# Hybrid block: causal attention, gated convolution, squared-ReLU MLP and a gated projection

A Trainium2 kernel in Tile, and a series of changes to it. Each change is traced through the code, then its result is given.

The kernel runs one block on 256 tokens with D = 2048: attention and a short convolution with gates, `w_o`, an MLP with squared ReLU, and a final gated projection. Most weights stream through `raw` buffers and are split into high and low float32r parts in eight `hi` and eight `lo` buffers, so that TensorE forms most products from three float32r terms. In the MLP a loop of NU = 72 steps interleaves the `cols` of one weight unit with `make` and `products`, a seven-product scheme whose sums gather in PSUM banks 0 to 6 and are stored when the side changes, while from step 7 `cols` and the transposes share bank 7. Most SBUF values live in one tag, `slot`, with 44 buffers. Tracked dependencies and slot releases order the engines, and from step 2 each engine's wrapped instructions also keep program order.

## The inputs

The reference program's inputs, by name, type and shape:

~~~text
x: float32 [1, 256, 2048]
p: float32 [1, 1, 256, 256]
g_mix: float32 [1, 2048]
w_in: float32 [1, 2048, 10240]
g_q: float32 [1, 128]
g_k: float32 [1, 128]
w_conv: float32 [1, 3, 1024]
w_attn_out: float32 [1, 1024, 2048]
w_conv_out: float32 [1, 1024, 2048]
w_o: float32 [1, 2048, 2048]
g_mlp: float32 [1, 2048]
w_up: float32 [1, 2048, 8192]
w_down: float32 [1, 8192, 2048]
g_ple: float32 [1, 2048]
w_ple_gate: float32 [1, 2048, 2048]
w_ple_proj: float32 [1, 256, 2048]
~~~

## The kernel

This version passes the check below.

~~~python
from contextlib import ExitStack
import concourse.bass as bass
import concourse.tile as tile
from concourse import mybir
from concourse.masks import make_causal_mask, make_identity
from concourse._compat import with_exitstack
F32 = mybir.dt.float32
F32R = mybir.dt.float32r
BF16 = mybir.dt.bfloat16
AF = mybir.ActivationFunctionType
ALU = mybir.AluOpType
AX = mybir.AxisListType
PSUM = bass.MemoryType.PSUM
N_SLOT = 44
N_PART = 8
P = 128
S = 256
D = 2048
NT = S // P
HEADS = 8
HD = 128
CW = 512
KU = 4
UNIT = 2048
HALF = UNIT // 2
EPS = 1e-6
SCALE = HD ** -0.5
MASKED = -3.0e38
G_MIX, G_MLP, G_PLE, G_Q, G_K, W_CONV = 0, 16, 32, 48, 49, 50
N_VEC = W_CONV + 24
@with_exitstack
def hybrid_block_kernel(ctx: ExitStack, tc: tile.TileContext, ins: dict, out: bass.AP):
    nc = tc.nc
    const = ctx.enter_context(tc.tile_pool(name="const", bufs=1))
    wp = ctx.enter_context(tc.tile_pool(name="wp", bufs=N_PART))
    bp = ctx.enter_context(tc.tile_pool(name="bp", bufs=N_SLOT))
    sm = ctx.enter_context(tc.tile_pool(name="sm", bufs=2))
    pp = ctx.enter_context(tc.tile_pool(name="pp", bufs=1, space=PSUM))
    dram = ctx.enter_context(tc.tile_pool(name="dram", bufs=1, space=bass.MemoryType.DRAM))
    def slot(shape, dtype, name):
        return bp.tile(shape, dtype, tag="slot", name=name)
    banks = {"acc": [0, 1, 2, 3, 4, 5], "tr": [6, 7]}
    def psum(kind, shape, name):
        i = banks[kind].pop(0)
        banks[kind].append(i)
        return pp.tile(shape, F32, tag=f"b{i}", name=name)
    def bank(name):
        return psum("acc", [P, CW], name)
    ordered = [False]
    last_split = {}
    def behind(ins):
        prev = last_split[ins.ins.engine]
        order = mybir.DependencyInfo(mybir.DependencyClass.NoSync, mybir.DependencyReason.DATA)
        tc.add_manual_dep(ins.ins, prev, order, reason="behind")
    def inorder(ins):
        return tc.keep_in_program_order(ins) if ordered[0] else ins
    def act(*args, **kw):
        return inorder(nc.scalar.activation(*args, **kw))
    def mm(*args, **kw):
        return inorder(nc.tensor.matmul(*args, **kw))
    ordered_loads = [True]
    def load(*args):
        dma = nc.sync.dma_start(*args)
        return tc.keep_in_program_order(dma) if ordered[0] or ordered_loads[0] else dma
    class vec_ops:
        def __getattr__(self, name):
            return lambda *args, **kw: inorder(getattr(nc.vector, name)(*args, **kw))
    dve = vec_ops()
    vec = const.tile([P, N_VEC], F32, name="vec")
    nc.scalar.dma_start(vec, ins["vec"])
    zero = const.tile([P, CW], BF16, name="zero")
    dve.memset(zero, 0.0)
    idle = psum("tr", [P, CW], "idle")
    for _ in range(9):
        mm(idle, zero[:, :P], zero, start=True, stop=True)
    half = const.tile([P, 8], F32, name="half")
    dve.memset(half, -0.5)
    warm = const.tile([P, 8], F32, name="warm")
    act(warm, half, AF.Copy)
    ident = const.tile([P, P], F32, name="ident")
    make_identity(nc, ident)
    ones = const.tile([P, P], F32, name="ones")
    nc.gpsimd.memset(ones, 1.0)
    mask = slot([P, 3, P], F32, "mask")
    make_causal_mask(nc, mask[:, 0, :], MASKED)
    nc.gpsimd.memset(mask[:, 1, :], 0.0)
    make_causal_mask(nc, mask[:, 2, :], MASKED)
    def col(i):
        return vec[:, i:i + 1]
    def rsqrt_mean(dst, sumsq, n, k):
        dve.tensor_scalar(dst, sumsq, 1.0 / n, EPS, op0=ALU.mult, op1=ALU.add)
        nc.gpsimd.tensor_tensor(dst, dst, half[:, :k], op=ALU.pow)
    def high(hi, src):
        act(hi, src, AF.Copy)
    def low(lo, src, hi):
        dve.tensor_sub(lo, src, hi.bitcast(F32))
    def split(hi, lo, src, gain=None):
        if gain is None:
            pair = act(hi, src, AF.Copy), dve.tensor_sub(lo, src, hi.bitcast(F32))
            last_split.update((i.ins.engine, i.ins.name) for i in pair)
        else:
            act(hi, src, AF.Copy, scale=gain)
            dve.scalar_tensor_tensor(lo, src, gain, hi.bitcast(F32), op0=ALU.mult, op1=ALU.subtract)
    def xsplit(xs, k, src, gain=None, room=None):
        x = slot([P, 2, S], F32R, "x") if room is None else room
        split(x[:, 0, :], x[:, 1, :], src, gain)
        xs[k] = x
    pending = []
    def run_pending(n):
        for _ in range(min(n, len(pending))):
            pending.pop(0)()
    def split_half(raw, step=HALF, between=None):
        hi = wp.tile([P, HALF], F32R, tag="hi", name="w_hi")
        lo = wp.tile([P, HALF], F32R, tag="lo", name="w_lo")
        for i in range(0, HALF, step):
            if between:
                between(i // step)
            split(hi[:, i:i + step], lo[:, i:i + step], raw[:, i:i + step])
        return hi, lo
    def load_unit(w):
        raw = wp.tile([P, UNIT], F32, tag="raw", name="raw", bufs=4)
        load(raw, w)
        return [split_half(raw[:, h * HALF:(h + 1) * HALF]) for h in range(2)]
    def load_half(w):
        raw = wp.tile([P, HALF], F32, tag="raw", name="raw", bufs=4)
        load(raw, w)
        return split_half(raw)
    def load_rows(w):
        raw = wp.tile([P, UNIT], F32, tag="raw", name="raw", bufs=4)
        load(raw.rearrange("p (n f) -> p n f", n=4), w.rearrange("n p f -> p n f"))
        src = raw.rearrange("p (n k m) -> p k n m", n=4, k=KU)
        halves = []
        for h in range(2):
            hi = wp.tile([P, HALF], F32R, tag="hi", name="w_hi")
            lo = wp.tile([P, HALF], F32R, tag="lo", name="w_lo")
            view = [t.rearrange("p (k n m) -> p k n m", n=4, k=2) for t in (hi, lo)]
            for j in range(2):
                split(view[0][:, j], view[1][:, j], src[:, 2 * h + j])
            halves.append((hi, lo))
        return halves
    def rows(units, xs, name, pops=1):
        nu = len(units)
        ps = [bank(f"ps_{name}_{t}") for t in range(NT)]
        for u, unit in enumerate(units):
            wt = unit()
            for j in range(KU):
                k = KU * u + j
                hi, lo = (p[:, (j % 2) * CW:(j % 2 + 1) * CW] for p in wt[j // 2])
                for t in range(NT):
                    xh, xl = (xs[k][:, i, t * P:(t + 1) * P] for i in range(2))
                    mm(ps[t], xh, hi, start=k == 0, stop=False)
                    mm(ps[t], xh, lo, start=False, stop=False)
                    mm(ps[t], xl, hi, start=False, stop=k == KU * nu - 1)
            run_pending(pops)
        return ps
    def qkv(c, loader=load_unit):
        return [lambda u=u: loader(ins["w_qkv"][c, u]) for u in range(4)]
    def tiles(wname, n, us=range(4)):
        w = ins[wname]
        return [lambda u=u: load_rows(w[n:n + 4, :, u * CW:(u + 1) * CW]) for u in us]
    def tile_of(wt, part, i):
        return wt[i // 8][part][:, (i % 8) * P:(i % 8 + 1) * P]
    def cols(wt, xs, name, at=0, nk=16, flush=None, ps=None):
        ps = bank(f"ps_{name}") if ps is None else ps
        def high(k):
            mm(ps, tile_of(wt, 0, at + k), xs[k].rearrange("p a s -> p (a s)"), start=k == 0, stop=k == nk - 1)
        for k in range(nk - 1):
            if k == flush:
                run_pending(len(pending))
            high(k)
        for k in range(nk):
            mm(ps[:, S:], tile_of(wt, 1, at + k), xs[k][:, 0, :], start=False, stop=False)
        high(nk - 1)
        return ps
    def summed(wt, xs, name, at=0, nk=16):
        ps = bank(f"ps_{name}")
        for k in range(nk):
            for part, i in ((0, 0), (0, 1), (1, 0)):
                mm(ps[:, :S], tile_of(wt, part, at + k), xs[k][:, i, :], start=(k, part, i) == (0, 0, 0), stop=k == nk - 1 and part == 1)
        return ps
    def total(dst, ps):
        act(dst, ps[:, S:], AF.Copy)
        dve.tensor_add(dst, ps[:, :S], dst)
    def temp(name):
        return sm.tile([P, S], F32, tag="temp", name=name, bufs=10)
    def square_sum(ss, i, src):
        if i == 0:
            act(ss, src, AF.Square)
        else:
            sq = slot([P, 2, S], F32, "sq")
            act(sq, src, AF.Square)
            dve.tensor_add(ss, ss, sq)
    def rstd_columns(ss, name, n=2):
        ps = psum("tr", [P, NT], f"ps_ss_{name}")
        for t in range(NT):
            for i in range(n):
                mm(ps[:, t:t + 1], ss[:, i, t * P:(t + 1) * P], ones[:, 0:1], start=i == 0, stop=i == n - 1)
        rstd = const.tile([P, NT], F32, name=f"rstd_{name}")
        rsqrt_mean(rstd, ps, D, NT)
        return rstd
    def one_part(ss):
        dve.tensor_add(ss[:, 0, :], ss[:, 0, :], ss[:, 1, :])
    def rstd_diag(rstd, name):
        diag = slot([P, NT, P], F32, f"diag_{name}")
        for t in range(NT):
            dve.tensor_scalar_mul(diag[:, t, :], ident, rstd[:, t:t + 1])
        return diag
    def rstd_rows(diag, name, tag="rstd_row"):
        ps = psum("tr", [P, S], f"ps_rstd_{name}")
        mm(ps, ones, diag.rearrange("p t s -> p (t s)"), start=True, stop=True)
        row = const.tile([P, S], F32, tag=tag, name=f"rstd_row_{name}")
        act(row, ps, AF.Copy)
        return row
    xT, st0, xraw = {}, {}, {}
    ss0 = slot([P, 2, S], F32, "ss0")
    def load_x(u, k=None):
        if u not in xraw:
            xraw[u] = slot([P, 2, S], F32, f"x_{u}")
        src = ins["xT"][u].rearrange("p (k s) -> p k s", s=S)
        if k is None:
            load(xraw[u], src)
        else:
            load(xraw[u][:, k, :], src[:, k, :])
    def first_chunks(chunks, names):
        ps = [[bank(f"ps_{name}_{t}") for t in range(NT)] for name in names]
        wt, raw = {}, {}
        ordered[0] = True
        def load_w(k, c):
            raw[k, c] = slot([P, CW], F32, "raw_first")
            load(raw[k, c], ins["w_qkv"][chunks[c], k // KU][:, k % KU * CW:(k % KU + 1) * CW])
        def product(c, k):
            hi, lo = (p[:, k % 2 * CW:(k % 2 + 1) * CW] for p in wt[c, k // 2])
            for i, w in ((0, hi), (0, lo), (1, hi)):
                for t in range(NT):
                    mm(ps[c][t], xT[k][:, i, t * P:(t + 1) * P], w, start=k == 0 and (i, w) == (0, hi), stop=k == 15 and i == 1)
        def parts(c, k):
            if k % 2 == 0:
                wt[c, k // 2] = tuple(wp.tile([P, HALF], F32R, tag=n, name=f"w_{n}") for n in ("hi", "lo"))
            return [p[:, k % 2 * CW:(k % 2 + 1) * CW] for p in wt[c, k // 2]]
        def load_k(k):
            if k == 0:
                load_w(0, 0)
                load_x(0, 0)
                load_w(0, 1)
                load_w(0, 2)
                load_x(0, 1)
            elif k < 16:
                for c in range(3):
                    load_w(k, c)
                if k % 2 == 1 and k < 15:
                    load_x(k // 2 + 1)
        for k in range(4):
            load_k(k)
        for k in range(16):
            load_k(k + 4)
            src, gain = xraw[k // 2][:, k % 2, :], col(G_MIX + k)
            x = xT[k] = slot([P, 2, S], F32R, "x")
            w = [parts(c, k) for c in range(3)]
            if k < 4:
                high(w[0][0], raw[k, 0])
                dve.tensor_scalar(x[:, 0, :], src, gain, None, op0=ALU.mult)
                low(w[0][1], raw[k, 0], w[0][0])
                dve.scalar_tensor_tensor(x[:, 1, :], src, gain, x[:, 0, :].bitcast(F32), op0=ALU.mult, op1=ALU.subtract)
            else:
                split(x[:, 0, :], x[:, 1, :], src, gain)
            for c in range(k < 4, 3):
                split(w[c][0], w[c][1], raw[k, c])
            if k % 2 == 1:
                square_sum(ss0, k // 2, xraw[k // 2])
            if k == 12:
                st0["gains"] = rstd_diag(vec[:, G_Q:G_Q + 2], "gains")
            if k < 12:
                for c in range(3):
                    product(c, k)
        for c in range(3):
            for k in range(12, 16):
                product(c, k)
            if c == 0:
                st0["col"] = rstd_columns(ss0, "mix")
                gains = rstd_rows(st0["gains"], "gains", "gains")
                st0["gains"] = gains.rearrange("p (i d) -> p i d", d=HD)
        ordered[0] = False
        return ps
    qs, ks, vs = {}, {}, {}
    def tokens(ps, name):
        parts = []
        for t in range(NT):
            raw = slot([P, CW], F32, f"{name}_{t}")
            act(raw, ps[t], AF.Copy, scale=st0["col"][:, t:t + 1])
            parts.append(raw)
        return parts
    def qk_evac(ps, name):
        parts = tokens(ps, name)
        ssq = sm.tile([P, NT, 4], F32, tag="ssqh", name=f"ssq_{name}")
        for t in range(NT):
            junk = sm.tile([P, HD], F32, tag="junk", name="junk", bufs=1)
            for h in range(4):
                act(junk, parts[t][:, h * HD:(h + 1) * HD], AF.Square, accum_out=ssq[:, t, h:h + 1])
        rinv = sm.tile([P, NT, 4, 1], F32, tag="rinvh", name=f"rinv_{name}")
        rsqrt_mean(rinv.rearrange("p t h o -> p (t h o)"), ssq.rearrange("p t h -> p (t h)"), HD, NT * 4)
        for t in range(NT):
            for h in range(4):
                x = parts[t][:, h * HD:(h + 1) * HD]
                dve.scalar_tensor_tensor(x, x, rinv[:, t, h, :], st0["gains"][:, name[0] == "k", :], op0=ALU.mult, op1=ALU.mult)
        rows_out = turned_room(f"turned_{name}")
        for t in range(NT):
            turn_out(rows_out[t * P:(t + 1) * P, :], parts[t])
        return rows_out
    def turn_out(dst, src, room=None):
        blocks = slot(src.shape, F32, "blocks") if room is None else room
        dve.transpose(blocks, src)
        nc.gpsimd.dma_start(dst, blocks if len(dst.shape) == 2 else blocks.rearrange("t (h c) -> t h c", c=S))
    def turn_in(dst, src):
        blocks = src.rearrange("(a i) (n b j) -> b i n a j", i=32, b=4, j=32)
        for b in range(4):
            nc.gpsimd.dma_start(dst[b * 32:(b + 1) * 32].rearrange("i n (a j) -> i n a j", j=32), blocks[b])
    def turned_room(name, tokens=S, columns=CW):
        return dram.tile([tokens, columns], F32, name=name)
    attnT, heads = {}, {}
    def head(h):
        c = h // 4
        o = (h % 4) * HD
        st = {}
        def fetch():
            st["qk"] = slot([P, 2, S], F32, f"qkT_{h}")
            for i, src in enumerate((qs[c], ks[c])):
                turn_in(st["qk"][:, i:i + 1, :], src[:, o:o + HD])
        def scores():
            if h % 4 < 3:
                heads[h + 1][0]()
            qk = st["qk"]
            ps = psum("tr", [P, 3, P], f"ps_s_{h}")
            mm(ps[:, 0, :], qk[:, 0, :P], qk[:, 1, :P], start=True, stop=True)
            mm(ps[:, 1:3, :], qk[:, 0, P:], qk[:, 1, :], start=True, stop=True)
            s = slot([P, 3, P], F32, f"s_{h}")
            dve.scalar_tensor_tensor(s, ps, SCALE, mask, op0=ALU.mult, op1=ALU.add)
            nmax = sm.tile([P, NT], F32, tag="nmax", name=f"nmax_{h}")
            den = sm.tile([P, NT], F32, tag="den", name=f"den_{h}")
            for t, part in enumerate((s[:, 0, :], s[:, 1:3, :].rearrange("p a b -> p (a b)"))):
                dve.tensor_reduce(nmax[:, t:t + 1], part, axis=AX.X, op=ALU.max, negate=True)
                act(part, part, AF.Exp, bias=nmax[:, t:t + 1], accum_out=den[:, t:t + 1])
            dve.reciprocal(den, den)
            dve.tensor_scalar_mul(s[:, 0, :], s[:, 0, :], den[:, 0:1])
            dve.tensor_scalar_mul(s[:, 1:3, :], s[:, 1:3, :], den[:, 1:2])
            out = turned_room(f"turned_p_{h}", P, 3 * P)
            turn_out(out, s.rearrange("p a b -> p (a b)"))
            st["pT"] = slot([P, 3, P], F32, f"pT_{h}")
            turn_in(st["pT"], out)
        def values():
            pT = st["pT"]
            ps = psum("tr", [P, S], f"ps_o_{h}")
            mm(ps, vs[c][0][:, o:o + HD], pT[:, 0:2, :], start=True, stop=False)
            mm(ps[:, P:], vs[c][1][:, o:o + HD], pT[:, 2, :], start=False, stop=True)
            xsplit(attnT, h, ps)
        heads[h] = fetch, scores, values
    for c in range(2):
        if c == 0:
            ps_q, ps_k, ps_v = first_chunks((0, 2, 4), ("q0", "k0", "v0"))
            qs[c], ks[c] = qk_evac(ps_q, "q0"), qk_evac(ps_k, "k0")
            vs[c] = tokens(ps_v, "v0")
        else:
            ps_q = rows(qkv(1), xT, "q1")
            ordered_loads[0] = False
            qs[c] = qk_evac(ps_q, "q1")
            ks[c] = qk_evac(rows(qkv(3), xT, "k1"), "k1")
            vs[c] = tokens(rows(qkv(5), xT, "v1"), "v1")
        for h in range(4 * c, 4 * c + 4):
            head(h)
        heads[4 * c][0]()
        none = lambda: None
        if c == 0:
            pending.extend((none,) * 6 + (heads[0][1], none, none, none, heads[0][2], heads[1][1]))
            pending.extend((heads[2][1], none, none, heads[3][1], heads[1][2], none))
        else:
            for h in range(4, 8):
                pending.extend((heads[h][1], heads[h - 2][2], none))
            pending.extend((heads[6][2], lambda: conv(0), lambda: conv(1), heads[7][2], lambda: conv(2), lambda: conv(3)))
    convT, turned_c = {}, {}
    def conv(j):
        u, cb = (t[:, j % 2, :] for t in turned_c[j // 2])
        y = temp("y")
        behind(act(y, u, AF.Copy, scale=col(W_CONV + 16 + j)))
        for d, w in ((1, 8), (2, 0)):
            behind(dve.scalar_tensor_tensor(y[:, d:], u[:, :S - d], col(W_CONV + w + j), y[:, d:], op0=ALU.mult, op1=ALU.add))
        behind(dve.tensor_mul(y, y, cb))
        xsplit(convT, j, y)
    def turned_tiles(parts, name, room=None):
        out = dram.tile([2, S, S], F32, name=f"turned_{name}")
        for t in range(NT):
            turn_out(out[:, t * P:(t + 1) * P, :].rearrange("h t c -> t h c"), parts[t])
        halves = []
        for i in range(2):
            halves.append(slot([P, 2, S], F32, f"{name}_{i}") if room is None else room[:, 2 * i:2 * i + 2, :])
            turn_in(halves[i], out[i])
        return halves
    for q in range(2):
        u = tokens(rows(tiles("w_in", 8 + 4 * q), xT, f"cc_{q}"), f"u_{q}")
        ps = rows(tiles("w_in", 16 + 4 * q), xT, f"cx_{q}")
        for t in range(NT):
            dve.scalar_tensor_tensor(u[t], ps[t], st0["col"][:, t:t + 1], u[t], op0=ALU.mult, op1=ALU.mult)
        u = turned_tiles(u, f"uT_{q}", wp.tile([P, 4, S], F32, tag="t", name="uT", bufs=2))
        cb = tokens(rows(tiles("w_in", 4 * q), xT, f"cb_{q}"), f"cb_{q}")
        for i, pair in enumerate(zip(u, turned_tiles(cb, f"cbT_{q}"))):
            turned_c[2 * q + i] = pair
    pending.extend([none] * 10)
    for j in range(4, 8):
        pending.extend((lambda j=j: conv(j), none))
    def transposed(n, src, done):
        ps = psum("tr", [P, 2, S], f"tr_{n}")
        for i in range(2):
            o = (n + i) % 4 * P
            for t in range(NT):
                nc.tensor.transpose(ps[:, i, t * P:(t + 1) * P], src[t][:, o:o + P], ident)
        done(n, ps)
    mT, m_raw = {}, {}
    def split_m(n, src):
        room = wp.tile([P, 2, 2, S], F32R, tag="t", name="x_m", bufs=2) if n < 4 else None
        for i in range(2):
            xsplit(mT, n + i, src[i], room=None if room is None else room[:, i])
    def fetch_m(n, src):
        m_raw[n] = [temp(f"m_{n + i}") for i in range(2)]
        for i in range(2):
            o = (n + i) % 4 * P
            turn_in(m_raw[n][i].unsqueeze(1), src[:, o:o + P])
    for c in range(4):
        gates = []
        for i in range(2):
            ps = rows(tiles("w_in", 24 + 16 * i + 4 * c), xT, f"g{i}_{c}", pops=2)
            g = [slot([P, CW], F32, f"g{i}_{c}_{t}") for t in range(NT)]
            for t in range(NT):
                act(g[t], ps[t], AF.Sigmoid, scale=st0["col"][:, t:t + 1])
            gates.append(g)
        run_pending(len(pending))
        for i, xs in enumerate((attnT, convT)):
            ps = rows(tiles("w_branch", 4 * c, range(2 * i, 2 * i + 2)), xs, f"y{i}_{c}")
            for t in range(NT):
                dve.tensor_mul(gates[i][t], ps[t], gates[i][t])
        for t in range(NT):
            dve.tensor_add(gates[0][t], gates[0][t], gates[1][t])
        if c < 3:
            rows_out = turned_room(f"turned_m_{c}")
            for t in range(NT):
                turn_out(rows_out[t * P:(t + 1) * P, :], gates[0][t], gates[1][t])
            for n in (4 * c, 4 * c + 2):
                fetch_m(n, rows_out)
                pending.extend([lambda: None] * 3 + [lambda n=n: split_m(n, m_raw[n])])
        else:
            for n in (4 * c, 4 * c + 2):
                pending.append(lambda n=n, m=gates[0]: transposed(n, m, lambda n, ps: split_m(n, [ps[:, i, :] for i in range(2)])))
    r = {}
    def add_to_r(n, src):
        dst = r[n // 2][:, n % 2, :]
        for i in range(2):
            dve.tensor_add(dst, src[:, i * S:(i + 1) * S], dst)
    for u in range(8):
        r[u] = slot([P, 2, S], F32, f"r_{u}")
        load(r[u], ins["xT"][u].rearrange("p (k s) -> p k s", s=S))
    hT = {}
    ss1 = slot([P, 2, S], F32, "ss1")
    r_kept = [dram.tile([P, 2, S], F32, tag=f"r{u}", name=f"r_kept_{u}") for u in range(8)]
    for n in range(16):
        add_to_r(n, cols(load_unit(ins["w_o"][n]), mT, f"o_{n}", flush=12))
        xsplit(hT, n, r[n // 2][:, n % 2, :], col(G_MLP + n))
        if n % 2 == 1:
            square_sum(ss1, n // 2, r[n // 2])
            if n == 15:
                one_part(ss1)
            nc.gpsimd.dma_start(r_kept[n // 2], r[n // 2])
    LEAD = 6
    N_GROUP, GROUP = 6, 4
    N_BOTH = N_GROUP * GROUP
    hP = {}
    uT, u_raw, wS, sums, wU, evac = {}, {}, {}, {}, {}, {}
    banks["acc"], banks["tr"] = [4, 5, 6], [2, 3]
    prod = {}
    units = [("up", i) for i in range(64)] + [("dn", (3, n)) for n in range(8, 16)]
    NU = len(units)
    units += [("pg", (n, n + 1, h)) for h in (1, 0) for n in range(0, LEAD, 2)]
    gates = {}
    items = []
    for i in range(N_GROUP):
        for side in ((0, 1), (1, 0))[i % 2]:
            items += [(side, j) for j in range(GROUP * i, GROUP * (i + 1))]
    items += [(0, j) for j in range(N_BOTH, 32)]
    first_of, last_of, seen, run = set(), set(), set(), []
    for a, b in zip([None] + items, items):
        if a is None or a[0] != b[0]:
            first_of.add(b)
            if a:
                last_of.add(a)
    FIRST = 5
    HALVED = {(0, 0), (0, 9)}
    staged = {g: [] for g in range(-2, NU + 4)}
    g = FIRST
    for a in items:
        assert g >= 2 * a[1] + 3
        for xs in ((0, 1), (2, 3)) if a in HALVED or a[1] >= N_BOTH else ((0, 1, 2, 3),):
            staged[g] = [(a, x) for x in xs]
            g += 1
    assert g == NU - 1
    def gate_part(n, wt, ks, first):
        ps = gates[n]
        def high_part(k):
            mm(ps, wt[0][:, k % 8 * P:(k % 8 + 1) * P], hP[k].rearrange("p a s -> p (a s)"), start=first and k == ks[0], stop=not first and k == ks[-1])
        last = 2 if first else 1
        for k in ks[:-last]:
            high_part(k)
        for k in ks:
            mm(ps[:, S:], wt[1][:, k % 8 * P:(k % 8 + 1) * P], hP[k][:, 0, :], start=False, stop=False)
        for k in ks[-last:]:
            high_part(k)
    def load_raw(g):
        if g < len(units) and g not in wU:
            kind, i = units[g]
            wU[g] = [wp.tile([P, UNIT], F32, tag="raw", name="raw", bufs=4)]
            if kind == "pg":
                for k, n in enumerate(i[:2]):
                    load(wU[g][0][:, k * HALF:(k + 1) * HALF], ins["w_ple_gate"][n][:, i[2] * HALF:(i[2] + 1) * HALF])
            else:
                load(wU[g][0], ins["w_up"][i] if kind == "up" else ins["w_down"][16 * i[0] + i[1]])
    def half_tiles(name):
        return tuple(wp.tile([P, HALF], F32R, tag=t, name=f"{name}_{t}") for t in ("hi", "lo"))
    def unit_half(g, h):
        if g >= len(units):
            return (lambda: None,) * 2
        raw = wU[g][0][:, h * HALF:(h + 1) * HALF]
        hi, lo = half_tiles("w")
        wU[g].append((hi, lo))
        return lambda: high(hi, raw), lambda: low(lo, raw, hi)
    LAST = len(items) - 8
    NATIVE = set(items[LAST:-4]) | {items[-1]}
    ADDED = {items[n] for n in range(GROUP, LAST) if (n - GROUP) % (2 * GROUP) in (0, 4, 6)} | set(items[LAST:])
    def pair_part(a, n, d):
        side, j = a
        n += 16 * (j // 8) + 8 * side
        k = 2 * (j % 8) + d
        return ins["w_down"][n:n + 4, :, k * P:(k + 1) * P].rearrange("n p m -> p n m")
    BLOCKS = ((0, 0), (4, 1), (4, 0), (0, 1))
    def load_pair(a):
        raw = wp.tile([P, 4, CW], F32, tag="raw", name="raw_s", bufs=4)
        wS[a]["raw"] = raw
        for i, block in enumerate(BLOCKS):
            if i != 2 or a not in ADDED:
                load(raw[:, i, :].rearrange("p (n m) -> p n m", n=4), pair_part(a, *block))
        if a in ADDED:
            nc.gpsimd.dma_start(wS[a]["t13"], raw[:, 0:2, :], accum_op=ALU.add)
    def load_added(a):
        wS[a] = {}
        if a in ADDED:
            t = wS[a]["t13"] = wp.tile([P, 2, CW], F32, tag="t", name="t13", bufs=2)
            for i in range(2):
                load(t[:, i, :].rearrange("p (n m) -> p n m", n=4), pair_part(a, *BLOCKS[2]))
    def sum_u(j):
        a11, a12, a21, a22 = (u_raw[2 * j + k][:, t * P:(t + 1) * P] for t in range(2) for k in range(2))
        s = slot([P, 4, P], F32, "s_raw")
        dve.tensor_sub(s[:, 0, :], a21, a22)
        dve.tensor_sub(s[:, 2, :], s[:, 0, :], a11)
        dve.tensor_sub(s[:, 1, :], a11, a21)
        dve.tensor_add(s[:, 3, :], a12, s[:, 2, :])
        return s
    def evacuated(ps, name, scale=None):
        st = slot([P, CW], F32, name)
        if scale is None:
            act(st, ps, AF.Copy)
        else:
            act(st, ps, AF.Copy, scale=scale)
        return st
    def keep(w, names, hi, lo):
        for i, name in enumerate(names):
            w[name] = hi[:, i * CW:(i + 1) * CW], lo[:, i * CW:(i + 1) * CW]
    def make(a, xs, evacuate, work):
        w, j = wS[a], a[1]
        raw = w["raw"]
        flat, halves = "p a f -> p (a f)", "p (a f) -> p a f"
        fresh = None
        if 0 in xs:
            if j not in sums:
                fresh = sum_u(j)
                sums[j] = tuple(slot([P, 4, P], F32R, f"s_{i}") for i in range(2))
            sh, sl = sums[j]
            for i, name in enumerate(("S1", "S3", "S2", "S4")):
                w[name] = sh[:, i, :], sl[:, i, :]
            if a in NATIVE:
                w["S1"], w["S3"] = fresh[:, 0, :], fresh[:, 1, :]
                fresh, sh, sl = (t[:, 2:, :] for t in (fresh, sh, sl))
            hi, lo = half_tiles("b")
            keep(w, ("B11", "B22"), hi, lo)
            src = raw[:, 0:2, :].rearrange(flat)
            high(hi, src)
            evacuate()
            if fresh is not None:
                high(sh, fresh)
            low(lo, src, hi)
            if a in ADDED:
                t13 = w["t13"]
            else:
                t13 = raw[:, 0:3:2, :]
                dve.tensor_add(t13, raw[:, 0:2, :], raw[:, 2:3, :].to_broadcast([P, 2, CW]))
            w["raw13"] = t13
        if 2 in xs:
            b21 = w["B21"] = tuple(slot([P, CW], F32R, f"b21_{n}") for n in range(2))
            high(b21[0], raw[:, 3, :])
            evacuate()
            out_turned()
            fill()
            dve.tensor_add(raw[:, 1, :], raw[:, 1, :], w["raw13"][:, 0, :])
            if 0 in xs:
                low(b21[1], raw[:, 3, :], b21[0])
                dve.tensor_add(raw[:, 3, :], raw[:, 1, :], raw[:, 3, :])
                raw24 = raw[:, 1:4:2, :]
            else:
                dve.tensor_add(raw[:, 2, :], raw[:, 1, :], raw[:, 3, :])
                low(b21[1], raw[:, 3, :], b21[0])
                raw24 = raw[:, 1:3, :]
                work()
        if 0 in xs:
            if fresh is not None:
                low(sl, fresh, sh)
            if 2 not in xs:
                work()
            out_turned()
            if a in NATIVE:
                w["T1"], w["T3"] = w["raw13"][:, 0, :], w["raw13"][:, 1, :]
                fill()
            else:
                t13 = half_tiles("t13")
                keep(w, ("T1", "T3"), *t13)
                view = [t.rearrange(halves, a=2) for t in t13]
                high(view[0], w["raw13"])
                fill()
                low(view[1], w["raw13"], view[0])
        if 2 in xs:
            t24 = half_tiles("t24")
            keep(w, ("T2", "T4"), *t24)
            view = [t.rearrange(halves, a=2) for t in t24]
            high(view[0], raw24)
            fill()
            low(view[1], raw24, view[0])
    PRODUCTS = ((("P1", "A11", "B11", 0, 3), ("P3", "S4", "B22", 0, 3)),
                (("P5", "S1", "T1", 0, 3), ("P7", "S3", "T3", 0, 2)),
                (("P7", "S3", "T3", 2, 3), ("P2", "A12", "B21", 0, 3)),
                (("P6", "S2", "T2", 0, 3), ("P4", "A22", "T4", 0, 3)))
    NAMES = ("P1", "P3", "P5", "P7", "P2", "P6", "P4")
    def products(a, x):
        j = a[1]
        for name, left, b, n0, n1 in PRODUCTS[x]:
            if a in first_of and n0 == 0:
                prod[name] = pp.tile([P, CW], F32, tag=f"b{int(name[1]) - 1}", name=name)
            if left[0] == "A":
                at = slice((int(left[1]) - 1) * P, int(left[1]) * P)
                k = 2 * j + int(left[2]) - 1
                xs = [uT[k][:, h, at] if k in uT else first_half(k)[:, h, :] for h in range(2)]
            else:
                xs = wS[a][left]
            if a in NATIVE and b in ("T1", "T3"):
                if n0 == 0:
                    mm(prod[name], xs, wS[a][b], start=a in first_of, stop=a in last_of or a == items[-1])
                continue
            for n in range(n0, n1):
                mm(prod[name], xs[n == 2], wS[a][b][n == 1], start=a in first_of and n == 0, stop=(a in last_of or a == items[-1]) and n == 2)
    parts = {(side, name): dram.tile([P, CW], F32, tag=f"part_{side}_{name}", name=f"part_{side}_{name}") for side in range(2) for name in NAMES}
    stored = set()
    def store(side, name):
        st = evacuated(prod[name], "part")
        how = {"accum_op": ALU.add} if (side, name) in stored else {}
        stored.add((side, name))
        nc.gpsimd.dma_start(parts[side, name], st, **how)
    def scaled(dst, src, by, other, how=ALU.add):
        dve.scalar_tensor_tensor(dst, src, by, other, op0=ALU.mult, op1=how)
    jobs, turns_due = [], []
    def fetch_part(side, h):
        tiles = {}
        for names in (("P2", "P4"), ("P3", "P5"), ("P1", "z"), ("P7", "P6")):
            t = slot([P, 2, S], F32, "part_in")
            for i, name in enumerate(names):
                tiles[name] = t[:, i, :]
                if name != "z":
                    load(tiles[name], parts[side, name][:, h * S:(h + 1) * S])
        p1, p2, p3, p4, p5, p6, p7, z = (tiles[n] for n in ("P1", "P2", "P3", "P4", "P5", "P6", "P7", "z"))
        def first():
            act(z, p1, AF.Copy, scale=up0)
            act(p1, p1, AF.Copy, scale=up1)
        jobs.extend((
            first,
            lambda: scaled(p7, p7, up1, p1),
            lambda: scaled(p2, p2, up0, z),
            lambda: scaled(p7, p6, up1, p7),
            lambda: scaled(z, p5, up0, z, ALU.subtract),
            lambda: scaled(p4, p4, up1, p7),
            lambda: (scaled(p3, p3, up0, z), turns_due.append((4 * side + h, (p2, p4)))),
            lambda: scaled(p5, p5, up1, p7, ALU.subtract),
            lambda: (scaled(p3, p6, down0, p3), turns_due.append((4 * side + 2 + h, (p3, p5)))),
        ))
    def turn_part(u, src):
        ps = bank("ps_part").rearrange("p (i s) -> p i s", i=2)
        for i in range(2):
            for t in range(NT):
                inorder(nc.tensor.transpose(ps[:, i, t * P:(t + 1) * P], src[t][:, i * P:(i + 1) * P], ident))
        def out():
            st = slot([P, 2, S], F32, "part_out")
            act(st, ps, AF.Copy)
            nc.gpsimd.dma_start(r_kept[u], st, accum_op=ALU.add)
        turned_out.append(out)
    filling, turned_out = [], []
    def out_turned():
        while turned_out:
            turned_out.pop(0)()
    def fill(n=1):
        for _ in range(min(n, len(filling))):
            filling.pop(0)()
    firsts = {}
    def first_half(k):
        return firsts[k // 4][:, k % 4 // 2]
    def up_sum(k, st):
        a = u_raw[k] = temp("a")
        dve.tensor_add(a, st[:, :S], st[:, S:])
    def up_parts(k):
        if k in uT:
            return uT[k], u_raw[k]
        return first_half(k), u_raw[k][:, :P]
    def up_high(k):
        act(u_raw[k], u_raw[k], AF.Relu)
        fill()
        act(u_raw[k], u_raw[k], AF.Square)
        fill()
        if k % 2 or k >= 2 * N_BOTH:
            uT[k] = slot([P, 2, S], F32R, "x")
        elif k % 4 == 0:
            firsts[k // 4] = slot([P, 2, 2, P], F32R, "x_first")
        x, src = up_parts(k)
        high(x[:, 0, :], src)
    def up_low(k):
        x, src = up_parts(k)
        low(x[:, 1, :], src, x[:, 0, :])
    def enter_high(n):
        hP[n] = slot([P, 2, S], F32R, "x")
        act(hP[n][:, 0, :], r[n // 2][:, n % 2, :], AF.Copy, scale=col(G_PLE + n))
    def enter_low(n):
        x = hP[n]
        dve.scalar_tensor_tensor(x[:, 1, :], r[n // 2][:, n % 2, :], col(G_PLE + n), x[:, 0, :].bitcast(F32), op0=ALU.mult, op1=ALU.subtract)
    squares = {}
    def square(u):
        squares[u] = slot([P, 2, S], F32, "sq") if squares else ss2
        act(squares[u], r[u], AF.Square)
    def add_square(u):
        if squares[u] is not ss2:
            dve.tensor_add(ss2, ss2, squares[u])
    def dn_done(q, n, st):
        y = temp("y_dn")
        dve.tensor_add(y, st[:, :S], st[:, S:])
        dve.tensor_mul(y, y, row1)
        to = r[n // 2][:, n % 2, :]
        if n < 12:
            nc.gpsimd.dma_start(to, y, accum_op=ALU.add)
        else:
            dve.tensor_add(to, to, y)
    def load_r(u):
        r[u] = slot([P, 2, S], F32, f"r_{u}")
        nc.gpsimd.dma_start(r[u], r_kept[u])
    fetching = {53: (1, 0), 56: (1, 1), 59: (0, 0), 62: (0, 1)}
    for g in range(2):
        load_raw(g)
        for h in range(2):
            for work in unit_half(g, h):
                work()
    load_raw(2)
    made = 4
    ended = None
    for g in range(NU):
        kind, i = units[g]
        ordered[0] = g > 1
        if g in (5, 7):
            banks["acc"] = [7, 5] if g == 5 else [7]
        reach = 1 if FIRST <= g < NU - 8 else 2
        for n in range(g + 2, g + reach + 2):
            load_raw(n)
        for a, x in staged[g + 1]:
            if x == 0:
                load_pair(a)
        for a, x in staged[g + 2]:
            if x == 0:
                load_added(a)
        if g in fetching:
            fetch_part(*fetching[g])
        for u in {NU - 8: (4, 5, 6, 7), NU - 4: (0, 1), NU - 3: (2, 3)}.get(g, ()):
            load_r(u)
        if g == NU - 3:
            ss2 = slot([P, 2, S], F32, "ss2")
        if g == NU - 2:
            praw = slot([P, 2, S], F32, "p")
            load(praw, ins["pT"].rearrange("p (k s) -> p k s", s=S))
        xs = hT if kind == "up" else {k: uT[16 * i[0] + k] for k in range(16)}
        ps = cols(wU[g][1:], xs, f"{kind}_{g}")
        ending = any(a in last_of for a, _ in staged[g - 1])
        carried = len(filling)
        if ending:
            assert not filling
            for a, x in staged[g - 1]:
                products(a, x)
        if g == 0:
            rstd1 = rstd_columns(ss1, "mlp", 1)
            scales = const.tile([P, 2 * NT], F32, name="scales")
            dve.tensor_mul(scales[:, :NT], rstd1, rstd1)
            dve.tensor_scalar_mul(scales[:, NT:], scales[:, :NT], -1.0)
            up0, up1, down0, down1 = (scales[:, t:t + 1] for t in range(2 * NT))
        if g == 1:
            row1 = rstd_rows(rstd_diag(scales, "mlp"), "mlp")
        done = [n for n in range(g) if n in evac] if g > 1 else []
        ups = [units[n][1] for n in done if units[n][0] == "up"]
        for k in ups:
            up_sum(k, evac.pop(done.pop(0)))
        halves = []
        while made < 2 * (g + reach) + 2 - (g == NU - 8):
            load_raw(made // 2)
            halves.append((made // 2, made % 2))
            made += 1
        for h in halves:
            on_act, on_dve = unit_half(*h)
            on_act()
            fill()
            on_dve()
        for k in ups:
            up_high(k)
        for k in ups:
            up_low(k)
        for n in done:
            dn_done(*units[n][1], evac.pop(n))
        taken = []
        queue = [] if ending else list(staged[g - 1])
        def take():
            if taken:
                return
            taken.append(evacuated(ps, kind))
            if ending:
                side = staged[g - 1][0][0][0]
                filling.extend(lambda name=name: store(side, name) for name in NAMES)
            if due and queue:
                products(*queue.pop(0))
                turn_part(*due.pop(0))
        due = [turns_due.pop(0)] if turns_due and queue else []
        def run_jobs():
            for _ in range(min(3, len(jobs))):
                jobs.pop(0)()
        fill(carried)
        if staged[g]:
            make(staged[g][0][0], [x for _, x in staged[g]], take, run_jobs)
        take()
        out_turned()
        if g == NU - 1:
            p1 = [evacuated(prod["P1"], "p1", by) for by in (up0, up1)]
            d, e = (slot([P, CW], F32, n) for n in "de")
            scaled(d, prod["P5"], up0, p1[0], ALU.subtract)
            scaled(e, prod["P3"], up0, d)
            f = slot([P, CW], F32, "f")
            scaled(f, prod["P7"], up1, p1[1])
        entering = {NU - 3: (8, 9), NU - 2: (10, 11, 12), NU - 1: (13, 14)}.get(g, ())
        for n in entering:
            enter_high(n)
            if n % 2 == 1:
                square(n // 2)
        for n in entering:
            enter_low(n)
        evac[g] = taken[0]
        if kind == "up" and i == 63:
            up_sum(i, evac.pop(g))
            up_high(i)
            up_low(i)
        for a, x in queue:
            products(a, x)
        assert not due
    assert not jobs and not turns_due
    half_of = {(n, h): (NU + n // 2 + (1 - h) * LEAD // 2, n % 2) for n in range(LEAD) for h in range(2)}
    def half_gate(n, h):
        g, i = half_of[n, h]
        if h == 1:
            gates[n] = bank(f"ps_pg_{n}")
        gate_part(n, wU[g][1 + i], range(8 * h, 8 * h + 8), h == 1)
    def prepare(n, h):
        g, i = half_of[n, h]
        if i == 0 and g not in wU:
            load_raw(g)
        return unit_half(g, i)
    def split_gate(n, h):
        for work in prepare(n, h):
            work()
    turned = {}
    def turn(n, m):
        transposed(n, m, lambda n, ps: turned.update({n // 2: ps}))
    def end_r(u):
        dve.tensor_add(r[u], turned[u], r[u])
        for n in (2 * u, 2 * u + 1):
            enter_high(n)
        square(u)
    def enter(u):
        for n in (2 * u, 2 * u + 1):
            enter_low(n)
    load_raw(NU + 3)
    banks["acc"], banks["tr"] = [7, 5, 1, 3, 4, 2], [0, 6]
    c11, u3, c12, c21, c22 = (slot([P, CW], F32, n) for n in ("c11", "u3", "c12", "c21", "c22"))
    scaled(c11, prod["P2"], up0, p1[0])
    scaled(u3, prod["P6"], up1, f)
    scaled(c21, prod["P4"], up1, u3)
    dn_done(3, 15, evac.pop(NU - 1))
    enter_high(15)
    square(7)
    enter_low(15)
    scaled(c12, prod["P6"], down0, e)
    scaled(c22, prod["P5"], up1, u3, ALU.subtract)
    half_gate(0, 1)
    low_part = {}
    def gate_high(n, h):
        do, low_part[n, h] = prepare(n, h)
        do()
    gate_high(4, 1)
    turns = ((0, (c11, c21)), (2, (c11, c21)), (4, (c12, c22)), (6, (c12, c22)))
    weights = ((4, 1), (5, 1), (0, 0), (1, 0), (2, 0))
    for u in range(4):
        turn(*turns[u])
        end_r(u)
        gate_high(*weights[u + 1])
        low_part[weights[u]]()
        enter(u)
        add_square((5, 6, 7, 0)[u])
        half_gate(u + 1, 1)
    half_gate(5, 1)
    for u in (1, 2, 3):
        add_square(u)
    one_part(ss2)
    low_part[2, 0]()
    pT = {}
    for k in range(2):
        xsplit(pT, k, praw[:, k, :])
    for n in range(2):
        half_gate(n, 0)
        if n == 0:
            rstd2 = rstd_columns(ss2, "ple", 1)
            split_gate(3, 0)
    ordered[0] = False
    def finish(n, gate, proj):
        y = temp(f"o_{n}")
        if n < 15:
            total(y, gate)
            dve.tensor_mul(y, y, row2)
        else:
            dve.tensor_mul(y, gate[:, :S], row2)
        act(y, y, AF.Sigmoid)
        if n < 15:
            z = temp(f"proj_{n}")
            if n < 4:
                dve.tensor_add(z, proj[:, :S], proj[:, S:])
            else:
                total(z, proj)
        else:
            z = proj[:, :S]
        dve.tensor_mul(y, z, y)
        dve.tensor_add(y, y, r[n // 2][:, n % 2, :])
        load(out[n * P:(n + 1) * P, :], y)
    ready, projs = [], {}
    for n in range(16):
        if n == 0:
            wproj = load_half(ins["w_ple_proj"][0])
            for m in range(4):
                projs[m] = evacuated(cols([wproj], pT, f"proj_{m}", at=2 * m, nk=2, ps=psum("tr", [P, CW], f"ps_proj_{m}")), "proj")
        elif n % 4 == 0:
            wproj = load_half(ins["w_ple_proj"][n // 4])
        if n < LEAD:
            if n >= 2:
                if n >= 4:
                    split_gate(n, 0)
                half_gate(n, 0)
            gate = gates[n]
        else:
            gate = (cols if n < 15 else summed)(load_unit(ins["w_ple_gate"][n]), hP, f"pg_{n}")
        if n < 4:
            proj = projs[n]
        else:
            proj = (cols if n < 15 else summed)([wproj], pT, f"proj_{n}", at=2 * (n % 4), nk=2)
        ready.append((n, gate, proj))
        if n == 0:
            continue
        if n == 1:
            row2 = rstd_rows(rstd_diag(rstd2, "ple"), "ple")
        for args in ready:
            finish(*args)
        ready = []
def _chunks(w):
    import numpy as _np
    k, n = w.shape
    w = w.reshape(k // (KU * P), KU, P, n // CW, CW).transpose(3, 0, 2, 1, 4)
    return _np.ascontiguousarray(w).reshape(n // CW, k // (KU * P), P, UNIT)
def _tiles(w):
    import numpy as _np
    k, n = w.shape
    w = w.reshape(k // D, 16, P, n // P, P).transpose(0, 3, 2, 1, 4)
    return _np.ascontiguousarray(w).reshape(-1, P, UNIT)
def kernel(**inputs):
    import numpy as _np
    import concourse.bacc as _bacc
    from concourse.bass_utils import run_bass_kernel_spmd as _run
    a = {k: _np.asarray(v) for k, v in inputs.items()}
    def pairs(v):
        t = v.T.reshape(-1, 2, P, S).transpose(0, 2, 1, 3)
        return _np.ascontiguousarray(t).reshape(-1, P, 2 * S)
    lay = {"xT": pairs(a["x"][0]), "pT": pairs(a["p"][0, 0])[0]}
    rows = [a[k][0].reshape(-1, P) for k in ("g_mix", "g_mlp", "g_ple", "g_q", "g_k", "w_conv")]
    lay["vec"] = _np.ascontiguousarray(_np.concatenate(rows, axis=0).T)
    w_in = a["w_in"][0]
    lay["w_qkv"] = _chunks(w_in[:, :3 * HEADS * HD])
    lay["w_in"] = _tiles(w_in[:, 3 * HEADS * HD:])
    lay["w_branch"] = _tiles(_np.concatenate([a["w_attn_out"][0], a["w_conv_out"][0]], axis=0))
    for k in ("w_o", "w_up", "w_down", "w_ple_gate"):
        lay[k] = _tiles(a[k][0])
    w = a["w_ple_proj"][0].reshape(2, P, 4, 4, P).transpose(2, 1, 3, 0, 4)
    lay["w_ple_proj"] = _np.ascontiguousarray(w).reshape(4, P, HALF)
    nc = _bacc.Bacc("TRN2", target_bir_lowering=False, num_devices=1)
    ins = {
        k: nc.dram_tensor(f"in_{k}_dram", v.shape, mybir.dt.from_np(v.dtype), kind="ExternalInput").ap()
        for k, v in lay.items()
    }
    out = nc.dram_tensor("out_dram", (D, S), F32, kind="ExternalOutput").ap()
    with tile.TileContext(nc) as tc:
        hybrid_block_kernel(tc, ins, out)
    r = _run(nc, [{f"in_{k}_dram": v for k, v in lay.items()}], core_ids=[0])
    return _np.ascontiguousarray(r.results[0]["out_dram"].T).reshape(1, S, D)
~~~

## The check

Each version is built for the chip and then run in the instruction-level simulator with its race detector on. The run must end, and the outputs must be finite and agree with the reference within bounds. A version can fail by a data race (a PSUM bank conflict among them), a semaphore race, a deadlock, NaN or inf, wrong values, a read of memory that it has not written, or a refusal by the build. The simulator fills memory that was never written with NaN and refuses most reads of bytes that still belong to an earlier tile. Tile gives a tile its slot at its first write; tiles of one tag take their slots in the order in which the code first writes them, while other ready work may be reordered; a deadlock over slots is found when the kernel is built.

## Change 1, to the kernel above

~~~diff
--- before.py
+++ after.py
@@ -528,7 +528,7 @@
         wU[g].append((hi, lo))
         return lambda: high(hi, raw), lambda: low(lo, raw, hi)
     LAST = len(items) - 8
-    NATIVE = set(items[LAST:-4]) | {items[-1]}
+    NATIVE = set(items[LAST:])
     ADDED = {items[n] for n in range(GROUP, LAST) if (n - GROUP) % (2 * GROUP) in (0, 4, 6)} | set(items[LAST:])
     def pair_part(a, n, d):
         side, j = a
@@ -757,14 +757,14 @@
     def load_r(u):
         r[u] = slot([P, 2, S], F32, f"r_{u}")
         nc.gpsimd.dma_start(r[u], r_kept[u])
-    fetching = {53: (1, 0), 56: (1, 1), 59: (0, 0), 62: (0, 1)}
+    fetching = {NU - 18: (1, 0), NU - 16: (1, 1), NU - 14: (0, 0), NU - 12: (0, 1)}
     for g in range(2):
         load_raw(g)
         for h in range(2):
             for work in unit_half(g, h):
                 work()
     load_raw(2)
-    made = 4
+    made = 1
     ended = None
     for g in range(NU):
         kind, i = units[g]
@@ -810,10 +810,10 @@
         for k in ups:
             up_sum(k, evac.pop(done.pop(0)))
         halves = []
-        while made < 2 * (g + reach) + 2 - (g == NU - 8):
-            load_raw(made // 2)
-            halves.append((made // 2, made % 2))
+        while made < g + reach:
             made += 1
+            load_raw(made)
+            halves += [(made, 0), (made, 1)]
         for h in halves:
             on_act, on_dve = unit_half(*h)
             on_act()
@@ -851,9 +851,7 @@
             d, e = (slot([P, CW], F32, n) for n in "de")
             scaled(d, prod["P5"], up0, p1[0], ALU.subtract)
             scaled(e, prod["P3"], up0, d)
-            f = slot([P, CW], F32, "f")
-            scaled(f, prod["P7"], up1, p1[1])
-        entering = {NU - 3: (8, 9), NU - 2: (10, 11, 12), NU - 1: (13, 14)}.get(g, ())
+        entering = {NU - 2: (8, 9), NU - 1: (10, 11, 12, 13, 14)}.get(g, ())
         for n in entering:
             enter_high(n)
             if n % 2 == 1:
@@ -896,7 +894,8 @@
             enter_low(n)
     load_raw(NU + 3)
     banks["acc"], banks["tr"] = [7, 5, 1, 3, 4, 2], [0, 6]
-    c11, u3, c12, c21, c22 = (slot([P, CW], F32, n) for n in ("c11", "u3", "c12", "c21", "c22"))
+    f, c11, u3, c12, c21, c22 = (slot([P, CW], F32, n) for n in ("f", "c11", "u3", "c12", "c21", "c22"))
+    scaled(f, prod["P7"], up1, p1[1])
     scaled(c11, prod["P2"], up0, p1[0])
     scaled(u3, prod["P6"], up1, f)
     scaled(c21, prod["P4"], up1, u3)
~~~

It makes all of the last eight items `NATIVE`, respaces `fetching`, prepares weights by whole units, enters `hP` 8 to 12 later, and computes `f` after the loop. Two things are to be checked: whether the 44 `slot` buffers suffice with the new `fetch_part` steps and the longer-held `s_raw` tiles, and whether the eight `hi`/`lo` buffers suffice when `g == NU - 8` prepares two whole units.

`fetch_part` takes four `part_in` tiles and queues nine `jobs`. `run_jobs` runs three a step, from step 55 on, since `make` calls `work()` only for items split over two steps. The four sets' jobs therefore run at 55–57, 58–60, 61–63 and 64–66, while the sets are fetched at 54, 56, 58 and 60.

At step 60 the slots hold 16 `hT` tiles, `uT[48]` to `uT[59]`, three whole sets (12), the two `sums[26]` tiles, `up` and `b21[0]`: 44. `s_raw` is gone, because its products on TensorE need nothing made after step 59. `low(b21[1], raw[:, 3, :], b21[0])` on VectorE needs one more. Behind it in VectorE's order stand the second set's last three jobs, T2 for `sums[26]`, the next `up_sum`, and unit 62's weights, for which `hT` is kept.

At `g == NU - 8`, two prepared units (4), unit 64 (2), `b` and `t24` make eight of eight, so that place holds. Step 60 comes first, and there no slot can be freed: a deadlock.

Verdict: it deadlocks.

Result: the version deadlocked.

~~~text
DeadlockException: Deadlock detected!
Tile b21_1_11522 (needed by I-11528, InstTensorTensor from kernel.py::67) is waiting for a slot of tag 'slot' of pool 'bp' (bufs=44); all of that tag's slots are held by b21_0_11521, part_in_11107, part_in_11110, part_in_11113, part_in_11115, part_in_11276, part_in_11279, part_in_11282, part_in_11284, part_in_11462, part_in_11465, part_in_11468, part_in_11470, s_0_11425, s_1_11426, up_11524, x_10419, x_10524, x_10651, x_10747, x_10854, x_10962, x_11057, x_11163, x_11239, x_11332, x_11417, x_11518, x_4789, x_4837, x_4887, x_4935, x_4987, x_5035, x_5087, x_5135, x_5187, x_5235, x_5287, x_5335, x [cut]
[cut]
~~~

## Change 2, to the kernel above

~~~diff
--- before.py
+++ after.py
@@ -601,7 +601,6 @@
             b21 = w["B21"] = tuple(slot([P, CW], F32R, f"b21_{n}") for n in range(2))
             high(b21[0], raw[:, 3, :])
             evacuate()
-            out_turned()
             fill()
             dve.tensor_add(raw[:, 1, :], raw[:, 1, :], w["raw13"][:, 0, :])
             if 0 in xs:
@@ -618,7 +617,6 @@
                 low(sl, fresh, sh)
             if 2 not in xs:
                 work()
-            out_turned()
             if a in NATIVE:
                 w["T1"], w["T3"] = w["raw13"][:, 0, :], w["raw13"][:, 1, :]
                 fill()
@@ -667,19 +665,36 @@
         nc.gpsimd.dma_start(parts[side, name], st, **how)
     def scaled(dst, src, by, other, how=ALU.add):
         dve.scalar_tensor_tensor(dst, src, by, other, op0=ALU.mult, op1=how)
-    jobs, turns_due = [], []
-    def fetch_part(side, h):
+    jobs, later = [], {}
+    def add_parts(side):
         tiles = {}
-        for names in (("P2", "P4"), ("P3", "P5"), ("P1", "z"), ("P7", "P6")):
-            t = slot([P, 2, S], F32, "part_in")
-            for i, name in enumerate(names):
-                tiles[name] = t[:, i, :]
-                if name != "z":
-                    load(tiles[name], parts[side, name][:, h * S:(h + 1) * S])
-        p1, p2, p3, p4, p5, p6, p7, z = (tiles[n] for n in ("P1", "P2", "P3", "P4", "P5", "P6", "P7", "z"))
+        for name in ("P1", "P7", "P2", "P6", "P5", "P4", "P3"):
+            tiles[name] = slot([P, CW], F32, "part_in")
+            load(tiles[name], parts[side, name])
+        p1, p2, p3, p4, p5, p6, p7 = (tiles[f"P{i}"] for i in range(1, 8))
+        z = slot([P, CW], F32, "part_in")
         def first():
             act(z, p1, AF.Copy, scale=up0)
             act(p1, p1, AF.Copy, scale=up1)
+        def turn(i, pair):
+            room = turned_room(f"turned_s_{side}_{i}")
+            blocks = [slot([P, CW], F32, "blocks") for _ in range(NT)]
+            for t in range(NT):
+                dve.transpose(blocks[t], pair[t])
+            def out():
+                for t in range(NT):
+                    nc.gpsimd.dma_start(room[t * P:(t + 1) * P, :], blocks[t])
+            def back():
+                st = []
+                for k in range(2):
+                    st.append(slot([P, 2, S], F32, "part_out"))
+                    turn_in(st[k], room[:, k * S:(k + 1) * S])
+                def add():
+                    for k in range(2):
+                        nc.gpsimd.dma_start(r_kept[4 * side + 2 * i + k], st[k], accum_op=ALU.add)
+                later.setdefault(step[0] + 1, []).append(add)
+            later.setdefault(step[0] + 1, []).append(out)
+            later.setdefault(step[0] + 2, []).append(back)
         jobs.extend((
             first,
             lambda: scaled(p7, p7, up1, p1),
@@ -687,24 +702,13 @@
             lambda: scaled(p7, p6, up1, p7),
             lambda: scaled(z, p5, up0, z, ALU.subtract),
             lambda: scaled(p4, p4, up1, p7),
-            lambda: (scaled(p3, p3, up0, z), turns_due.append((4 * side + h, (p2, p4)))),
+            lambda: turn(0, (p2, p4)),
+            lambda: scaled(p3, p3, up0, z),
             lambda: scaled(p5, p5, up1, p7, ALU.subtract),
-            lambda: (scaled(p3, p6, down0, p3), turns_due.append((4 * side + 2 + h, (p3, p5)))),
+            lambda: scaled(p3, p6, down0, p3),
+            lambda: turn(1, (p3, p5)),
         ))
-    def turn_part(u, src):
-        ps = bank("ps_part").rearrange("p (i s) -> p i s", i=2)
-        for i in range(2):
-            for t in range(NT):
-                inorder(nc.tensor.transpose(ps[:, i, t * P:(t + 1) * P], src[t][:, i * P:(i + 1) * P], ident))
-        def out():
-            st = slot([P, 2, S], F32, "part_out")
-            act(st, ps, AF.Copy)
-            nc.gpsimd.dma_start(r_kept[u], st, accum_op=ALU.add)
-        turned_out.append(out)
-    filling, turned_out = [], []
-    def out_turned():
-        while turned_out:
-            turned_out.pop(0)()
+    filling, step = [], [0]
     def fill(n=1):
         for _ in range(min(n, len(filling))):
             filling.pop(0)()
@@ -757,7 +761,7 @@
     def load_r(u):
         r[u] = slot([P, 2, S], F32, f"r_{u}")
         nc.gpsimd.dma_start(r[u], r_kept[u])
-    fetching = {53: (1, 0), 56: (1, 1), 59: (0, 0), 62: (0, 1)}
+    adding = {53: 1, 58: 0}
     for g in range(2):
         load_raw(g)
         for h in range(2):
@@ -780,8 +784,11 @@
         for a, x in staged[g + 2]:
             if x == 0:
                 load_added(a)
-        if g in fetching:
-            fetch_part(*fetching[g])
+        step[0] = g
+        for work in later.pop(g, ()):
+            work()
+        if g in adding:
+            add_parts(adding[g])
         for u in {NU - 8: (4, 5, 6, 7), NU - 4: (0, 1), NU - 3: (2, 3)}.get(g, ()):
             load_r(u)
         if g == NU - 3:
@@ -826,7 +833,6 @@
         for n in done:
             dn_done(*units[n][1], evac.pop(n))
         taken = []
-        queue = [] if ending else list(staged[g - 1])
         def take():
             if taken:
                 return
@@ -834,18 +840,13 @@
             if ending:
                 side = staged[g - 1][0][0][0]
                 filling.extend(lambda name=name: store(side, name) for name in NAMES)
-            if due and queue:
-                products(*queue.pop(0))
-                turn_part(*due.pop(0))
-        due = [turns_due.pop(0)] if turns_due and queue else []
         def run_jobs():
-            for _ in range(min(3, len(jobs))):
+            for _ in range(min(2, len(jobs))):
                 jobs.pop(0)()
         fill(carried)
         if staged[g]:
             make(staged[g][0][0], [x for _, x in staged[g]], take, run_jobs)
         take()
-        out_turned()
         if g == NU - 1:
             p1 = [evacuated(prod["P1"], "p1", by) for by in (up0, up1)]
             d, e = (slot([P, CW], F32, n) for n in "de")
@@ -865,10 +866,10 @@
             up_sum(i, evac.pop(g))
             up_high(i)
             up_low(i)
-        for a, x in queue:
-            products(a, x)
-        assert not due
-    assert not jobs and not turns_due
+        if not ending:
+            for a, x in staged[g - 1]:
+                products(a, x)
+    assert not jobs and not later
     half_of = {(n, h): (NU + n // 2 + (1 - h) * LEAD // 2, n % 2) for n in range(LEAD) for h in range(2)}
     def half_gate(n, h):
         g, i = half_of[n, h]
~~~

It replaces the TensorE transposes of the part sums by `dve.transpose` and a DRAM round trip, handles each side whole in `add_parts`, and spreads the stages through `later`. Two things are to be checked: whether the 44 `slot` buffers hold both sides' `part_in`, `blocks` and `part_out` tiles without a deadlock, and whether every `add` into `r_kept` is issued before the `load_r` that reads it.

`add_parts` loads seven `part_in` tiles, and `first` writes an eighth, `z`. Side 1 starts at step 53. `make` calls `work()` only for split items, from step 55, two jobs each time, so six of eleven jobs are done by step 57. Only `p1` has met its last reader, so seven tiles stay; at step 58 side 0 loads seven more.

The slots then hold these 14, 16 `hT` tiles, `uT[48]` to `uT[57]`, the two `sums[25]` tiles, `up` and `b21[0]`: 44. `low(b21[1], raw[:, 3, :], b21[0])` on VectorE needs another. Behind it in program order stand `turn(0, (p2, p4))` and the other jobs, T2 for `sums[25]`, `up_sum`, and unit 60's weights, for which `hT` is kept. Nothing held can be released.

By code order the adds come three steps after their turns: 61 and 63 for side 1, before `load_r` at 64; 66 and 68 for side 0, before those at 68 and 69. That place holds, but the loop deadlocks at step 58.

Verdict: it deadlocks.

Result: the version deadlocked.

~~~text
DeadlockException: Deadlock detected!
Tile b21_1_11330 (needed by I-11336, InstTensorTensor from kernel.py::67) is waiting for a slot of tag 'slot' of pool 'bp' (bufs=44); all of that tag's slots are held by b21_0_11329, part_in_10811, part_in_10813, part_in_10815, part_in_10817, part_in_10819, part_in_10821, part_in_10823, part_in_11266, part_in_11268, part_in_11270, part_in_11272, part_in_11274, part_in_11276, part_in_11278, s_0_11238, s_1_11239, up_11332, x_10419, x_10524, x_10651, x_10747, x_10869, x_10966, x_11061, x_11155, x_11230, x_11326, x_4789, x_4837, x_4887, x_4935, x_4987, x_5035, x_5087, x_5135, x_5187, x_5235, x_528 [cut]
[cut]
~~~

## Change 3, to the kernel above

~~~diff
--- before.py
+++ after.py
@@ -601,7 +601,6 @@
             b21 = w["B21"] = tuple(slot([P, CW], F32R, f"b21_{n}") for n in range(2))
             high(b21[0], raw[:, 3, :])
             evacuate()
-            out_turned()
             fill()
             dve.tensor_add(raw[:, 1, :], raw[:, 1, :], w["raw13"][:, 0, :])
             if 0 in xs:
~~~

It removes the `out_turned()` call from the `2 in xs` branch of `make`, leaving those in the `0 in xs` branch and after `take()`. Two things are to be checked: whether `ps_part` is copied out of its bank before the next `cols` writes that bank, and whether each `part_out` tile gets its slot and reaches `r_kept[u]` before the matching `load_r`.

From step 7 `banks["acc"]` is `[7]`, so in the loop `ps_part` and every `cols` share tag `b7` with one buffer, and the next `cols` waits for `act(st, ps, AF.Copy)`. Jobs end at steps 57, 60, 63 and 66, so turns fall at 58, 59, 61, 62, 64, 65, 67 and 68. Of these steps only the even ones lose a call, and there the `out_turned()` after `take()` drains the list in the same step. ScalarE first meets, at 58 and 64, the job `first`, and then `high(view[0], raw24)`. At the fullest, step 68, units 69 and 70, `b`, `t13` and `t24` use seven of eight `hi` buffers, so it needs nothing from the next `cols`.

`part_out` now follows `b21[1]`. The tightest step is 62: 16 `hT`, 14 `uT`, 8 `part_in`, 2 `sums`, `up`, 2 `b21` and `part_out` make 44 of 44. `s_raw` and the turned pair leave through TensorE work that does not wait on this copy. Parts 4–7 are added by step 62, before `load_r` at 64; 0 and 1 by 67, before 68; 2 and 3 by 68, before 69.

Verdict: it passes the check.

Result: the version passed the check.

## Change 4, to the kernel above

~~~diff
--- before.py
+++ after.py
@@ -528,7 +528,7 @@
         wU[g].append((hi, lo))
         return lambda: high(hi, raw), lambda: low(lo, raw, hi)
     LAST = len(items) - 8
-    NATIVE = set(items[LAST:-4]) | {items[-1]}
+    NATIVE = set(items[LAST:])
     ADDED = {items[n] for n in range(GROUP, LAST) if (n - GROUP) % (2 * GROUP) in (0, 4, 6)} | set(items[LAST:])
     def pair_part(a, n, d):
         side, j = a
@@ -554,9 +554,9 @@
         a11, a12, a21, a22 = (u_raw[2 * j + k][:, t * P:(t + 1) * P] for t in range(2) for k in range(2))
         s = slot([P, 4, P], F32, "s_raw")
         dve.tensor_sub(s[:, 0, :], a21, a22)
-        dve.tensor_sub(s[:, 2, :], s[:, 0, :], a11)
-        dve.tensor_sub(s[:, 1, :], a11, a21)
-        dve.tensor_add(s[:, 3, :], a12, s[:, 2, :])
+        dve.tensor_sub(s[:, 1, :], s[:, 0, :], a11)
+        dve.tensor_sub(s[:, 2, :], a11, a21)
+        dve.tensor_add(s[:, 3, :], a12, s[:, 1, :])
         return s
     def evacuated(ps, name, scale=None):
         st = slot([P, CW], F32, name)
@@ -764,7 +764,7 @@
             for work in unit_half(g, h):
                 work()
     load_raw(2)
-    made = 4
+    made = 1
     ended = None
     for g in range(NU):
         kind, i = units[g]
@@ -810,10 +810,10 @@
         for k in ups:
             up_sum(k, evac.pop(done.pop(0)))
         halves = []
-        while made < 2 * (g + reach) + 2 - (g == NU - 8):
-            load_raw(made // 2)
-            halves.append((made // 2, made % 2))
+        while made < g + reach:
             made += 1
+            load_raw(made)
+            halves += [(made, 0), (made, 1)]
         for h in halves:
             on_act, on_dve = unit_half(*h)
             on_act()
@@ -851,9 +851,7 @@
             d, e = (slot([P, CW], F32, n) for n in "de")
             scaled(d, prod["P5"], up0, p1[0], ALU.subtract)
             scaled(e, prod["P3"], up0, d)
-            f = slot([P, CW], F32, "f")
-            scaled(f, prod["P7"], up1, p1[1])
-        entering = {NU - 3: (8, 9), NU - 2: (10, 11, 12), NU - 1: (13, 14)}.get(g, ())
+        entering = {NU - 2: (8, 9), NU - 1: (10, 11, 12, 13, 14)}.get(g, ())
         for n in entering:
             enter_high(n)
             if n % 2 == 1:
@@ -896,7 +894,8 @@
             enter_low(n)
     load_raw(NU + 3)
     banks["acc"], banks["tr"] = [7, 5, 1, 3, 4, 2], [0, 6]
-    c11, u3, c12, c21, c22 = (slot([P, CW], F32, n) for n in ("c11", "u3", "c12", "c21", "c22"))
+    f, c11, u3, c12, c21, c22 = (slot([P, CW], F32, n) for n in ("f", "c11", "u3", "c12", "c21", "c22"))
+    scaled(f, prod["P7"], up1, p1[1])
     scaled(c11, prod["P2"], up0, p1[0])
     scaled(u3, prod["P6"], up1, f)
     scaled(c21, prod["P4"], up1, u3)
~~~

It makes all of the last eight items `NATIVE`, reorders two results in `sum_u`, prepares weights by whole units, and moves `f` and some `entering` steps later. Two things are to be checked: whether the planes `sum_u` writes match the names `S1`, `S3`, `S2`, `S4` that `make` gives them, and whether the `hi`/`lo` buffers suffice when `g == NU - 8` prepares two whole units.

`make` names planes 0 to 3 by `("S1", "S3", "S2", "S4")`. In the version it starts from, plane 1 is `a11 - a21`, which is S3, and plane 2 is `a21 - a22 - a11`, which is S2. `sum_u` now writes `a21 - a22 - a11` to plane 1 and `a11 - a21` to plane 2, while the names stay. S1 and S4 keep their values, but S2 and S3 are exchanged. `NATIVE` items take `fresh[:, 1, :]` as S3 too, so every item is affected.

`products` then forms P7 from the old S2 with T3, and P6 from the old S3 with T2. The two errors do not cancel: P6 alone enters `c12`, and both enter `c21` and `c22`; `fetch_part` combines the stored sums in the same way. Three of the four output quadrants are wrong.

At `g == NU - 8`, units 65 and 66 take four `hi` and four `lo` buffers, unit 64 two, `b` one and `t24` one: eight of eight, since a `NATIVE` item takes no `t13` pair. Nothing stops the run, and the MLP's output carries wrong values.

Verdict: it gives wrong values.

Result: the version gave wrong values.

~~~text
output 0 (1, 256, 2048): relative error 1.369e+00 (under 2e-2 is asked for); farthest at (0, 8, 647): 17.088163375854492 for -1.4509575366973877
~~~

## Change 5, to the kernel above

~~~diff
--- before.py
+++ after.py
@@ -837,15 +837,14 @@
             if due and queue:
                 products(*queue.pop(0))
                 turn_part(*due.pop(0))
-        due = [turns_due.pop(0)] if turns_due and queue else []
+        due = [turns_due.pop(0)] if turns_due else []
         def run_jobs():
-            for _ in range(min(3, len(jobs))):
+            for _ in range(min(4, len(jobs))):
                 jobs.pop(0)()
         fill(carried)
         if staged[g]:
             make(staged[g][0][0], [x for _, x in staged[g]], take, run_jobs)
         take()
-        out_turned()
         if g == NU - 1:
             p1 = [evacuated(prod["P1"], "p1", by) for by in (up0, up1)]
             d, e = (slot([P, CW], F32, n) for n in "de")
~~~

It pops `turns_due` without testing `queue`, runs up to four `jobs` a step instead of three, and drops the `out_turned()` after `take()`. Two things are to be checked: whether `queue` is nonempty at every step that fills `due`, so that `assert not due` holds, and whether `make` drains `turned_out` after each `turn_part`, before the next `cols` writes the same bank.

`work()` runs at steps 55 to 70, when items are split. With four jobs a step and nine per fetch at 53, 56, 59 and 62, `turns_due` gains entries at steps 56, 57, 58, 59, 61 (two), 63 and 64. One is popped per step, so turns fall at 57 to 60 and 62 to 65. `queue` is empty only if `staged[g - 1]` is empty or `ending` is true. `staged` is filled from 5 to 70, and the last item of `last_of`, (1, 23), is staged at 50, so `ending` is last true at 51. At every turn `queue` has two entries, `take()` uses `due`, and the assertion holds.

`staged[g]` is also nonempty at 57 to 65, so `make` runs and its `evacuate()` is the call that reaches `turn_part`. Its `2 in xs` branch calls `out_turned()` right after `evacuate()`; its `0 in xs` branch does so after `work()`. Each `ps_part` is copied in its own step, before the next `cols` on bank 7. The adds also precede `load_r`: parts 4–7 by step 60 against 64, parts 0–3 by 65 against 68 and 69. No job or turn comes later than in the kernel above, so no `part_in` tile is held longer.

Verdict: it passes the check.

Result: the version passed the check.
